# A change to a kernel

A Trainium2 kernel in Tile. Each change is traced through the code before it is run; then its result is given, and at the end why.

## The inputs

From the reference program:

~~~python
D_MODEL = 1024
BATCH = 1
SEQ = 512
DEPTH = 1
PLE_DIM = 256
RMS_EPS = 1e-6
ROPE_THETA = 10000.0
RET_HEADS = 8
RET_DK = D_MODEL // RET_HEADS
RET_DV = 2 * RET_DK
RET_CHUNK = 128
RET_QK_W = RET_HEADS * RET_DK
RET_V_W = RET_HEADS * RET_DV
NSA_HEADS = 16
NSA_GROUPS = 2
NSA_HPG = NSA_HEADS // NSA_GROUPS
NSA_DH = 64
NSA_Q_W = NSA_HEADS * NSA_DH
NSA_KV_W = NSA_GROUPS * NSA_DH
NSA_GATE_W = 3 * NSA_HEADS
CMP_LEN = 32
CMP_STRIDE = 16
CMP_HIDDEN = 256
SEL_BLOCK = 64
SEL_TOPN = 8
WINDOW = 512
NSA_QBLOCK = 64
FORCE_SCORE = 1e6
NEG_INF = -1e30
MLP_HIDDEN = 4 * D_MODEL
IN_SPLITS = [RET_QK_W, RET_QK_W, RET_V_W, RET_V_W, NSA_Q_W] + [NSA_KV_W] * 6 + [NSA_GATE_W]
D_IN = sum(IN_SPLITS)
kernel_name = "hybrid_retention_nsa_gated_block"
_drawn_inputs = setup_inputs
def setup_inputs(seed: int = 0) -> dict:
    key = jax.random.key(seed)
    ks = jax.random.split(key, 24)
    nrm = lambda k, shape, fan_in: jax.random.normal(k, shape, jnp.float32) * (fan_in ** -0.5)
    gain = lambda k, shape: 1.0 + 0.02 * jax.random.normal(k, shape, jnp.float32)
    L = DEPTH
    offs = jax.random.randint(ks[2], (BATCH, 1), 0, 1024, dtype=jnp.int32)
    return {
        "x": jax.random.normal(ks[0], (BATCH, SEQ, D_MODEL), jnp.float32),
        "p": jax.random.normal(ks[1], (DEPTH, BATCH, SEQ, PLE_DIM), jnp.float32),
        "positions": offs + jnp.arange(SEQ, dtype=jnp.int32)[None, :],
        "norm_mix_g": gain(ks[3], (L, D_MODEL)),
        "w_in": nrm(ks[4], (L, D_MODEL, D_IN), D_MODEL),
        "ret_gn_g": gain(ks[5], (L, RET_V_W)),
        "w_ret_o": nrm(ks[6], (L, RET_V_W, D_MODEL), RET_V_W),
        "cmp_pe_k": 0.1 * jax.random.normal(ks[7], (L, CMP_LEN, NSA_DH), jnp.float32),
        "cmp_k_w1": nrm(ks[8], (L, CMP_LEN * NSA_DH, CMP_HIDDEN), CMP_LEN * NSA_DH),
        "cmp_k_w2": nrm(ks[9], (L, CMP_HIDDEN, NSA_DH), CMP_HIDDEN),
        "cmp_pe_v": 0.1 * jax.random.normal(ks[10], (L, CMP_LEN, NSA_DH), jnp.float32),
        "cmp_v_w1": nrm(ks[11], (L, CMP_LEN * NSA_DH, CMP_HIDDEN), CMP_LEN * NSA_DH),
        "cmp_v_w2": nrm(ks[12], (L, CMP_HIDDEN, NSA_DH), CMP_HIDDEN),
        "w_nsa_o": nrm(ks[13], (L, NSA_Q_W, D_MODEL), NSA_Q_W),
        "w_merge_gate": nrm(ks[14], (L, D_MODEL, 2 * D_MODEL), D_MODEL),
        "w_out": nrm(ks[15], (L, D_MODEL, D_MODEL), D_MODEL),
        "norm_mlp_g": gain(ks[16], (L, D_MODEL)),
        "w_mlp_up": nrm(ks[17], (L, D_MODEL, MLP_HIDDEN), D_MODEL),
        "w_mlp_down": nrm(ks[18], (L, MLP_HIDDEN, D_MODEL), MLP_HIDDEN),
        "norm_ple_g": gain(ks[19], (L, D_MODEL)),
        "w_ple_gate": nrm(ks[20], (L, D_MODEL, D_MODEL), D_MODEL),
        "w_ple_proj": nrm(ks[21], (L, PLE_DIM, D_MODEL), PLE_DIM),
        "norm_final_g": gain(ks[22], (D_MODEL,)),
    }
def setup_inputs(seed=0):
    import zlib
    import numpy as np
    out = dict(_drawn_inputs(seed))
    spreads = {}
    factors = {'norm_mix_g': 4.362,
     'ret_gn_g': 8.0,
     'cmp_pe_k': 22.559,
     'cmp_pe_v': 30.16,
     'norm_mlp_g': 12.611,
     'norm_ple_g': 200.0,
     'norm_final_g': 22.487,
     'w_ple_gate': 21.688,
     'p': 8.0,
     'w_ple_proj': 8.0}
    for name, (base, spread) in spreads.items():
        noise = np.random.default_rng([zlib.crc32(name.encode()), seed]).standard_normal(out[name].shape)
        drawn = base * np.exp(spread * noise) if base else spread * noise
        out[name] = __import__('jax').numpy.asarray(drawn.astype(out[name].dtype))
    for name, factor in factors.items():
        out[name] = (out[name] * factor).astype(out[name].dtype)
    return out
~~~

## The kernel

This version passes the check below. Parts that the changes do not touch are left out, as marked.

~~~python
from contextlib import ExitStack
import numpy as np
import concourse.bass as bass
import concourse.tile as tile
from concourse import mybir
F32 = mybir.dt.float32
F32R = mybir.dt.float32r
I32 = mybir.dt.int32
AF = mybir.ActivationFunctionType
ALU = mybir.AluOpType
AX = mybir.AxisListType
PSUM = bass.MemoryType.PSUM
P = 128
S = 512
D = 1024
KT = D // P
NH = 8
NQ = 4
EPS = 1e-6
NEG = -1e30
GELU_C = 0.7978845608028654
MAGIC = 1.5 * 2.0**23
MAGIC_HI = 1.5 * 2.0**33
TWO_PI_1 = 6.28125
TWO_PI_2 = 0.00193500518798828125
# ... lines 26 to 33 stand in the diff
        self.src, self.n, self.width = src, n, width
        self.raw, self.hi, self.lo = None, {}, {}
    def parts(self, c0=0, c1=None):
        return [(self, i) for i in range(c0 // self.width, -(-(c1 or self.n) // self.width))] if self.width else [(self, 0)]
    def cols(self, c0, c1):
        i = c0 // self.width
# ... lines 40 to 47 stand in the diff
    a, b = list(a), list(b)
    while a or b:
        if not b or (a and ca / ta <= cb / tb):
            ca += a[0].cost
            out.append(a.pop(0))
        else:
            cb += b[0].cost
            out.append(b.pop(0))
    return out
# ... lines 57 to 59 left out
def _layer_kernel(ctx, tc, a, out):
    nc = tc.nc
    pe, act, dve, pool, sp = nc.tensor, nc.scalar, nc.vector, nc.gpsimd, nc.sync
    ctx.enter_context(tc.manual_schedule())
    open_pools = {}
    P_ = {}
    def open_(name, **kw):
        g = tc.tile_pool(name=name, reuse_waits="tile", **kw)
        P_[name] = g.__enter__()
        open_pools[name] = g
        return P_[name]
    def close(*names):
        for n in names:
            open_pools.pop(n).__exit__(None, None, None)
    const = open_("const", bufs=1)
    wp = open_("wp", bufs=2)
    sm = open_("sm", bufs=2)
    dram = open_("dram", bufs=1, space=bass.MemoryType.DRAM)
    psp = open_("psp", bufs=1, space=PSUM)
    def bank(tag, shape=(P, S)):
        return psp.tile(list(shape), F32, tag=tag, name="ps_" + tag, bufs={"s": 2, "t": 2}.get(tag, 1))
    psp.tile([P, 2 * S], F32, tag="s", name="ps_s", bufs=2)
    order, pieces_ = [], []
    deferred = []
    done, issued = set(), [0]
    def issue(p):
        if p.raw is None:
            assert pieces_[issued[0]] is p
# ... lines 88 to 104 stand in the diff
    def used(p):
        done.add(p)
        while issued[0] < len(pieces_) and (issued[0] < 3 or pieces_[issued[0] - 3] in done):
            issue(pieces_[issued[0]])
    def defer(fn):
        deferred.append(fn)
    def run(items):
        for it in items:
            order.extend(it.parts)
        for p, _ in order:
            if p not in pieces_:
                pieces_.append(p)
        n = 0
        for it in items:
            for _ in it.parts:
                split(n)
# ... lines 121 to 134 stand in the diff
            if it.post:
                it.post()
    def mm3(ps, sh, sl, mh, ml, first, last):
        pe.matmul(ps, sh, mh, start=first, stop=False)
        pe.matmul(ps, sh, ml, start=False, stop=False)
        pe.matmul(ps, sl, mh, start=False, stop=last)
    def dense(tag, pieces, xs, post, nsub=2, off=0):
        st = {}
        get, nk = xs
        mats = [(pieces[(k + off) // 8], (k + off) % 8 * P, k) for k in range(nk)]
        its, seen = [], set()
        for part in np.array_split(np.arange(nk), nsub):
            mine = [mats[i] for i in part]
            new = []
            for p, c, _ in mine:
                for q in p.parts(c, c + P):
                    if q not in seen:
                        seen.add(q)
                        new.append(q)
            def go(mine=mine):
                if "ps" not in st:
                    st["ps"] = bank(tag)
                x = get()
                for p, c, k in mine:
                    mm3(st["ps"], *p.cols(c, c + P), *x[k], k == 0, k == nk - 1)
# ... lines 160 to 182 stand in the diff
    gains = const.tile([P, 40], F32, name="gains")
    ident = cst[:, C_ID : C_ID + P]
    ident_r = const.tile([P, P], F32R, name="ident_r")
    mask_r = const.tile([P, 256], F32R, name="mask_r")
    ones = const.tile([P, P], F32, name="ones")
# ... lines 188 to 217 stand in the diff
        open_("kv", bufs=1)
        kv = P_["kv"]
        T["kc1"] = [kv.tile([P, 32 + 2 * S], F32R, name=f"kc1_{g}") for g in range(2)]
        T["kc2"] = [kv.tile([P, 32 + 2 * S], F32R, name=f"kc2_{g}") for g in range(2)]
        T["vcat"] = kv.tile([P, 2, 2, NQ, 128], F32R, name="vcat")
        T["vcmp"] = kv.tile([64, 2, 128], F32R, name="vcmp")
        hp = open_("h", bufs=1, side="right")
        T["h"] = [(hp.tile([P, S], F32R, name=f"h_hi{k}"), hp.tile([P, S], F32R, name=f"h_lo{k}")) for k in range(KT)]
        nx = open_("nx", bufs=1, side="right")
        T["cos_n"] = nx.tile([P, S], F32, name="cos_n")
        T["sin_n"] = nx.tile([P, S], F32, name="sin_n")
# ... lines 229 to 309 stand in the diff
        dve.stream_shuffle(t2, ps, HALF_SHUFFLE)
# ... lines 311 to 318 stand in the diff
            pv = T["nv"][t]
            vv = pv[:, 0:256].rearrange("p (r g d) -> p r g d", r=2, g=2)
            act.activation(vcat[:, :, :, t, 0:64], vv, AF.Copy)
            act.activation(gate[:, t, :], pv[:, 256:NV], AF.Tanh, scale=0.5)
# ... lines 323 to 328 stand in the diff
            w = w_nv[k // 3].cols(k % 3 * NV, (k % 3 + 1) * NV)
# ... lines 330 to 338 stand in the diff
        T["pes"] = n1.tile([P, 2, 16], F32, name="pes")
        T["w2"] = n1.tile([P, 2, 2, 128], F32, name="w2")
        sp.dma_start(T["pes"], a["cmp_pe"])
# ... lines 342 to 348 stand in the diff
            for hf in range(2):
                win = T["dup"][i][:, g, 16 * hf : 16 * hf + 496].rearrange("p (n j s) -> p j n s", j=8, s=2)[:, :, :, 0]
                dve.tensor_tensor(
                    T["blk"][i][:, 8 * hf : 8 * hf + 8, 31 * g : 31 * g + 31],
                    win,
                    T["pes"][:, i, 8 * hf : 8 * hf + 8].unsqueeze(2).broadcast_to([P, 8, 31]),
                    op=ALU.add,
                )
    def post_vc(ps):
        for g in range(2):
            r_ = slice(64 * g, 64 * g + 64)
            act.activation(T["dup"][1][0:64, g, :], ps[r_], AF.Copy)
            act.activation(T["dup"][1][64:128, g, 0 : S - 1], ps[r_, 1:], AF.Copy)
# ... lines 362 to 371 stand in the diff
            dve.tensor_tensor(t1, t1, t2, op=ALU.add)
            for g in range(2):
                r_ = slice(64 * g, 64 * g + 64)
                o_ = slice(64 * (1 - g), 64 * (1 - g) + 64)
                src = t1[r_].rearrange("p (b j) -> p b j", b=NQ)
                d1 = T["kc1"][g][:, 32:].rearrange("p (b r j) -> p b r j", b=NQ, r=2)[:, :, br, :]
                d2 = T["kc2"][g][:, 32:].rearrange("p (b r j) -> p b r j", b=NQ, r=2)[:, :, br, :]
# ... lines 379 to 387 stand in the diff
    def compress(i):
        w1 = [Piece(a["cmp_w1"][i, c], width=0) for c in range(4)]
        st = {}
        its = []
# ... lines 392 to 398 stand in the diff
            def post(c=c):
                if c < 3:
# ... lines 401 to 415 stand in the diff
                pe.transpose(st["pt"][:, k, 0:62], st["gl"][0:62, k * P : (k + 1) * P], ident[0:62, 0:62])
        def turned():
            st["ht"] = P_["n1"].tile([P, 2, 64], F32, tag="ht", name="ht")
            dve.tensor_copy(st["ht"][:, :, 0:62], st["pt"][:, :, 0:62])
        its.append(Item(0.3, turn, turned))
        def second():
            p2 = st["p2"] = bank("t", (P, 2, 64))
            ht = st["ht"]
            if i == 0:
                for k in range(2):
                    pe.matmul(p2[:, 0, 0:62], T["w2"][:, 0, k, :], ht[:, k, 0:62], start=k == 0, stop=k == 1)
            else:
                for g in range(2):
                    for k in range(2):
                        pe.matmul(p2[0:31, g, :], ht[:, k, 31 * g : 31 * g + 31], T["w2"][:, 1, k, 0:64], start=k == 0, stop=k == 1)
        def store():
# ... lines 432 to 440 left out
            else:
# ... lines 442 to 445 left out
                act.activation(vcmp[32:64], vcmp[0:32].bitcast(F32), AF.Copy)
        its.append(Item(0.3, second, store))
        return its
    def ret_start():
        open_("rt", bufs=1, side="right")
# ... lines 451 to 458 stand in the diff
            rw = P_["rw"]
            t1 = rw.tile([P, S], F32, tag="t1", name="rope1")
            t2 = rw.tile([P, S], F32, tag="t2", name="rope2")
            cos, sin = T["cos_r"], T["sin_r"]
            dve.tensor_tensor(t1, ps, cos, op=ALU.mult)
# ... lines 464 to 470 stand in the diff
        def dec():
            R[h]["sil"] = P_["rw"].tile([P, 2, S], F32, tag="sil", name="sil", bufs=2)
        its.append(Item(0, dec))
        for e in range(2):
# ... lines 475 to 481 stand in the diff
            vh = P_["rw"].tile([P, NQ, 256], F32R, tag="vh", name="vh")
# ... lines 483 to 492 stand in the diff
                    R[h]["pv"] = [bank("d", (P, 2, 256)), bank("v", (P, 2, 256))]
                if k2 == 2:
                    R[h]["dec"] = P_["rw"].tile([P, S], F32, tag="dec", name="dec")
                    sp.dma_start(R[h]["dec"], a["decay"][h])
                for t in range(NQ):
                    q = slice(t * P, (t + 1) * P)
                    for k in (2 * k2, 2 * k2 + 1):
# ... lines 500 to 507 stand in the diff
        r["in"] = []
        its = []
        def inner(m2):
            def go():
                r["pi"] = [bank("t"), bank("t")]
                for i in range(2):
# ... lines 514 to 516 left out
                    mm3(r["pi"][i][:, : S - mb * P], kh[:, c], kl[:, c], qh[:, mb * P :], ql[:, mb * P :], True, True)
            def post():
                for i in range(2):
                    mb = 2 * m2 + i
# ... lines 521 to 527 stand in the diff
            po = r["po"] = bank("s", (P, NQ, 256))
            vh, vl = r["v"]
            for nb in range(NQ):
                for mb in range(nb + 1):
# ... lines 532 to 534 left out
        def post():
            po = r["po"]
            mv = sm.tile([P, NQ, 2], F32, tag="mv", name="mv")
            bs = sm.tile([P, NQ, 6], F32, tag="bs", name="bs")
            for nb in range(NQ):
                dve.bn_stats(bs[:, nb, :], po[:, nb, :])
            for nb in range(NQ):
# ... lines 542 to 551 stand in the diff
            for nb in range(NQ):
                for e in range(2):
                    pe.transpose(r["pt"][:, e, nb * P : (nb + 1) * P], r["on"][:, nb, e * P : (e + 1) * P], ident)
        def gated():
            r["ret"] = []
            for e in range(2):
                t = P_["rw"].tile([P, S], F32, tag="t4", name="gated", bufs=2)
                g = G_GN + 2 * h + e
                dve.scalar_tensor_tensor(t, r["pt"][:, e, :], gains[:, g : g + 1], r["sil"][:, e, :], op0=ALU.mult, op1=ALU.mult)
# ... lines 561 to 567 stand in the diff
    def ret_out(pr):
        its = []
        for n2 in range(KT // 2):
            p = Piece(a["w_ret_o"][pr, n2])
            for i in range(2):
                n = 2 * n2 + i
                def post(ps, n=n):
                    o = T["o_ret"][:, n, :]
                    if pr == 0:
                        act.activation(o, ps, AF.Copy)
                    else:
# ... lines 579 to 603 stand in the diff
    def post_q(quad, pr):
        def post(ps):
            if pr == 0:
# ... lines 607 to 610 left out
            for o in range(2):
                r_ = slice(64 * o, 64 * o + 64)
                o_ = slice(64 * (1 - o), 64 * (1 - o) + 64)
                act.activation(qc[r_, 2 * pr + o, :], t1[r_], AF.Copy, scale=0.125)
                dve.scalar_tensor_tensor(qc[o_, 2 * pr + o, :], t1[r_], 0.125, qc[r_, 2 * pr + o, :].bitcast(F32), op0=ALU.mult, op1=ALU.subtract)
        return post
# ... lines 617 to 625 stand in the diff
        open_("aw", bufs=1, side="right")
    add(Item(0, att_start))
    nsa_t = [None] * 4
    class Unit:
        def __init__(self, quad, qt):
            self.quad, self.qt, self.g = quad, qt, quad // 2
            self.qs = slice(qt * P, (qt + 1) * P)
            self.nk = (qt + 1) * P
            self.blocks = [(kb, br) for kb in range(qt + 1) for br in range(2)]
            if qt == 3:
                self.spans, self.base = [(0, 512, 32), (512, 1024, 544)], 0
            else:
                self.spans, self.base = [(224, 512, 0)] + ([(512, 512 + 256 * qt, 288)] if qt else []), 256
            self.t, self.pt = {}, {}
# ... lines 640 to 761 left out
        steps = []
# ... lines 763 to 772 left out
        post = [[] for _ in range(length + 8)]
# ... lines 774 to 792 left out
    slots = []
    carry = []
    for u, nxt in zip([None] + units, units + [None]):
        steps, post = window(u, nxt)
        while len(carry) < len(post):
            carry.append([])
        for k, st in enumerate(steps):
# ... lines 800 to 811 left out
    for _ in range(50):
# ... lines 813 to 818 left out
    for (st, po), c in zip(slots, costs):
# ... lines 820 to 841 left out
        def post_m(ps, n=n):
# ... lines 843 to 857 left out
        T["rb1"] = xp.tile([P, S], F32, name="rb1")
# ... lines 859 to 861 left out
        hi, lo = T["gx"][n]
        x = T["x1"][n]
        gc = gains[:, g + n : g + n + 1]
        act.activation(hi, x, AF.Copy, scale=gc)
        dve.scalar_tensor_tensor(lo, x, gc, hi.bitcast(F32), op0=ALU.mult, op1=ALU.subtract)
        if n == 0:
            T[acc] = P_["ew"].tile([P, S], F32, tag="acc", name="acc")
            act.activation(T[acc], x, AF.Square)
        else:
            sq = P_["ew"].tile([P, S], F32, tag="sq", name="sq")
# ... lines 872 to 877 left out
        def post_x(ps, n=n):
# ... lines 879 to 886 left out
            t = P_["ew"].tile([P, S], F32, tag="t1", name="relu")
            dve.scalar_tensor_tensor(t, ps, 0.0, T["rb1"], op0=ALU.max, op1=ALU.mult)
# ... lines 889 to 895 left out
    def down(hf, n):
        def post(ps):
            x = T["x1"][n]
            dve.tensor_tensor(x, ps, x, op=ALU.add)
            if hf == 1:
# ... lines 901 to 914 stand in the diff
    items += sum((down(1, n) for n in range(KT)), [])
    def ple_start():
        close("hid")
# ... lines 918 to 935 left out
    pw = {}
# ... lines 937 to 939 left out
        ew = P_["ew"]
        th = ew.tile([P, S], F32, tag="t1", name="pth")
        act.activation(th, pw[nh][t], AF.Tanh, scale=T["rh"][:, t : t + 1])
        dve.scalar_tensor_tensor(th, th, 1.0, T["ppf"][:, t, f], op0=ALU.add, op1=ALU.mult)
        dve.scalar_tensor_tensor(x2, th, 0.5, x2, op0=ALU.mult, op1=ALU.add)
        sq = ew.tile([P, S], F32, tag="sq", name="sq")
        act.activation(sq, x2, AF.Square, accum_out=T["ss2"][:, t, nh : nh + 1])
# ... lines 947 to 956 left out
    def ple(nh, c):
        p = Piece(a["w_ple_gate"][nh, c])
        its = []
        for kk in range(2):
            for t in range(NQ):
                def go(kk=kk, t=t):
                    if c == kk == t == 0:
                        pw[nh] = [bank(x) for x in ("d", "v", "s", "s")]
                    q = slice(t * P, (t + 1) * P)
                    k = 2 * c + kk
                    mm3(pw[nh][t], T["gx"][k][0][:, q], T["gx"][k][1][:, q], *p.cols(kk * S, (kk + 1) * S), k == 0, k == KT - 1)
                last = c == 3 and kk == 1
# ... lines 969 to 975 stand in the diff
    run(items)
    close("fp", "ew", "xp", "psp", "dram", "sm", "wp", "const")
def _tiles(w):
# ... lines 979 to 983 left out
def _constants():
# ... lines 985 to 990 left out
    for qt in range(NQ):
        seen = 16 * n[None, :] + 31 <= (qt * P + i)[:, None]
        c[:, C_CADD + 32 * qt : C_CADD + 32 * qt + 32] = np.where(seen, 0.0, NEG)
        if qt == 0:
            c[:, C_C01 : C_C01 + 32] = seen
    def inv(dim):
# ... lines 997 to 1005 stand in the diff
    return c, decay.astype(np.float32)
def layout(x, p, positions, norm_mix_g, w_in, ret_gn_g, w_ret_o, cmp_pe_k, cmp_k_w1, cmp_k_w2, cmp_pe_v, cmp_v_w1, cmp_v_w2,
           w_nsa_o, w_merge_gate, w_out, norm_mlp_g, w_mlp_up, w_mlp_down, norm_ple_g, w_ple_gate, w_ple_proj, norm_final_g):
# ... lines 1009 to 1011 left out
    rq, rk, rv, rg, nq, kc, vc, ksl, vsl, kw, vw, ng = (w[:, s:e] for s, e in zip(col[:-1], col[1:]))
# ... lines 1013 to 1015 left out
    def cols(v):
        return v.reshape(-1, P).T
# ... lines 1018 to 1023 left out
    ident = np.arange(64)
# ... lines 1025 to 1037 left out
        "w_nsa": _tiles(np.concatenate([rot(kc), vc, rot(ksl), rot(kw), rot(nq)], 1))[0],
# ... lines 1039 to 1064 left out
~~~

## The check

Each version is built for the chip and then run in the instruction-level simulator with its race detector on. The run must end, and the outputs must be finite and agree with the reference within bounds. A version can fail by a data race, a semaphore race, a deadlock, NaN or inf, wrong values, a read of memory that it has not written, or a refusal by the build. The simulator fills memory that was never written with NaN and refuses most reads of bytes that still belong to an earlier tile. Tile gives a tile its slot at its first write; tiles of one tag take their slots in the order in which the code first writes them, while other ready work may be reordered; a deadlock over slots is found when the kernel is built. The race detector takes semaphore waits and drains, with what follows from them, as order. Queue order serves between TensorE's matmuls and transposes, except in the row-tile case below; on another engine it does not order a compute instruction's write after an earlier compute instruction's read, whatever the distance. It also counts as data races, when nothing orders them, two engines on one PSUM bank and 32-partition quadrant, reads included; two matmuls from different row tiles of one tiling mode into one bank and quadrant; and two Pool instructions in which different Q7 cores both read or both write the same 16 partitions, the cores being counted from each operand's start partition. A wait on an engine's compute instruction covers its earlier compute instructions. Most reads of SBUF or PSUM bytes last written under another tensor's name are refused, padding included.

## Change 1, to the kernel above

~~~diff
--- before.py
+++ after.py
@@ -26,8 +26,8 @@
 TWO_PI_3 = 6.283185307179586 - TWO_PI_1 - TWO_PI_2
 HALF_SHUFFLE = [(j + 16) % 32 for j in range(32)]
 C_ID, C_MASK, C_CADD, C_C01 = 0, 128, 384, 512
-C_INVR, C_SGNR, C_INVN, C_SGNN = 544, 545, 546, 547
-C_COLS = 548
+C_INVR, C_SGNR, C_INVN, C_SGNN = 544, 545, 547, 548
+C_COLS = 550
 G_MIX, G_MLP, G_PLE, G_GN = 0, 8, 16, 24
 class Piece:
     def __init__(self, src, n=1024, width=512):
@@ -40,8 +40,9 @@
         c = slice(c0 - i * self.width, c1 - i * self.width)
         return self.hi[i][:, c], self.lo[i][:, c]
 class Item:
-    def __init__(self, cost, pe=None, post=None, parts=()):
+    def __init__(self, cost, pe=None, post=None, parts=(), look=None):
         self.cost, self.pe, self.post, self.parts = cost, pe, post, tuple(parts)
+        self.look = (4 - len(self.parts) if self.parts else 0) if look is None else look
 def weave(a, b):
     ta, tb = sum(i.cost for i in a) or 1, sum(i.cost for i in b) or 1
     out, ca, cb = [], 0.0, 0.0
@@ -88,17 +89,17 @@
             issued[0] += 1
             p.raw = wp.tile([P, p.n], F32, tag="raw", name="raw", bufs=3)
             sp.dma_start(p.raw, p.src)
-    def split(n):
-        if n >= len(order):
-            return
+    def split(n, low=True):
         p, i = order[n]
         issue(p)
-        if p.width and i not in p.hi:
-            c = slice(i * p.width, min((i + 1) * p.width, p.n))
-            w = c.stop - c.start
-            p.hi[i] = wp.tile([P, w], F32R, tag="hi", name="hi", bufs=4)
+        if not p.width:
+            return
+        c = slice(i * p.width, min((i + 1) * p.width, p.n))
+        if i not in p.hi:
+            p.hi[i] = wp.tile([P, c.stop - c.start], F32R, tag="hi", name="hi", bufs=4)
             act.activation(p.hi[i], p.raw[:, c], AF.Copy)
-            p.lo[i] = wp.tile([P, w], F32R, tag="lo", name="lo", bufs=4)
+        if low and i not in p.lo:
+            p.lo[i] = wp.tile([P, c.stop - c.start], F32R, tag="lo", name="lo", bufs=4)
             dve.tensor_tensor(p.lo[i], p.raw[:, c], p.hi[i].bitcast(F32), op=ALU.subtract)
             if c.stop == p.n:
                 used(p)
@@ -121,14 +122,14 @@
                 n += 1
             if it.pe:
                 it.pe()
-            if it.parts:
-                for j in range(n, n + 4 - len(it.parts)):
-                    if j < len(order) and not order[j][0].width:
-                        break
-                    split(j)
-                for p, _ in it.parts:
-                    if not p.width:
-                        used(p)
+            for p, _ in it.parts:
+                if not p.width:
+                    used(p)
+            ahead, j = it.look, n
+            while ahead and j < len(order) and order[j][0].raw:
+                ahead -= bool(order[j][0].width)
+                split(j, ahead > 0)
+                j += 1
             if it.pe and it.cost > 0.25:
                 for fn in [deferred.pop(0) for _ in range(len(deferred))]:
                     fn()
@@ -160,23 +161,36 @@
             fin = (lambda: post(st["ps"])) if part[-1] == nk - 1 else None
             its.append(Item(0.65 * len(mine), go, fin, new))
         return its
-    def rsqrt(v, n, tag):
-        t = sm.tile([P, n], I32, tag=tag + "t", name="rs_t")
+    def rsqrt(v, n, tag, eng=dve):
         yi = sm.tile([P, n], I32, tag=tag + "y", name="rs_y")
         q = sm.tile([P, n], F32, tag=tag + "q", name="rs_q")
+        r = sm.tile([P, n], F32, tag=tag + "r", name="rs_r")
         y = yi.bitcast(F32)
-        dve.tensor_single_scalar(t, v.bitcast(I32), 1, op=ALU.logical_shift_right)
-        dve.tensor_scalar(yi, t, -1.0, float(0x5F3759DF), op0=ALU.mult, op1=ALU.add)
-        for _ in range(3):
-            dve.tensor_tensor(q, y, y, op=ALU.mult)
-            dve.scalar_tensor_tensor(q, q, -0.5, v, op0=ALU.mult, op1=ALU.mult)
-            dve.scalar_tensor_tensor(y, q, 1.5, y, op0=ALU.add, op1=ALU.mult)
+        dve.tensor_scalar(yi, v.bitcast(I32), -0.5, float(0x5F3759DF), op0=ALU.mult, op1=ALU.add)
+        def then(o, x, c, op, z):
+            if eng is pool:
+                eng.tensor_single_scalar(x, x, c, op=op)
+                eng.tensor_tensor(o, x, z, op=ALU.mult)
+            else:
+                eng.scalar_tensor_tensor(o, x, c, z, op0=op, op1=ALU.mult)
+        eng.tensor_tensor(q, y, y, op=ALU.mult)
+        eng.tensor_tensor(q, q, v, op=ALU.mult)
+        eng.tensor_scalar(r, q, 0.375, -1.25, op0=ALU.mult, op1=ALU.add)
+        eng.tensor_tensor(r, r, q, op=ALU.mult)
+        then(y, r, 1.875, ALU.add, y)
+        eng.tensor_tensor(q, y, y, op=ALU.mult)
+        then(q, q, -0.5, ALU.mult, v)
+        then(y, q, 1.5, ALU.add, y)
         return y
-    def parts(pool_, t, tag, name, **kw):
+    def parts(pool_, t, tag, name, late=False, **kw):
         hi = pool_.tile(list(t.shape), F32R, tag=tag + "h", name=name + "h", **kw)
         lo = pool_.tile(list(t.shape), F32R, tag=tag + "l", name=name + "l", **kw)
         act.activation(hi, t, AF.Copy)
-        dve.tensor_tensor(lo, t, hi.bitcast(F32), op=ALU.subtract)
+        low = lambda: dve.tensor_tensor(lo, t, hi.bitcast(F32), op=ALU.subtract)
+        if late:
+            defer(low)
+        else:
+            low()
         return hi, lo
     T = {"blk": {}}
     cst = const.tile([P, C_COLS], F32, name="cst")
@@ -188,30 +202,29 @@
     half_pi = const.tile([P, 1], F32, name="half_pi")
     gate = const.tile([P, NQ, 48], F32, name="gate")
     pp_dram = dram.tile([P, NQ, D], F32, name="pp_dram")
-    def token_rstd(acc, tag):
+    def token_rstd(accs, tag):
         def sums():
             ps = bank("t")
             for t in range(NQ):
-                pe.matmul(ps[:, 2 * t : 2 * t + 2], T[acc][:, t * P : (t + 1) * P], ones[:, 0:2], start=True, stop=True)
+                for i, acc in enumerate(accs):
+                    pe.matmul(ps[:, 2 * t : 2 * t + 2], T[acc][:, t * P : (t + 1) * P], ones[:, 0:2], start=i == 0, stop=i == len(accs) - 1)
             T["ss"] = ps
         def after():
             v = sm.tile([P, NQ], F32, tag=tag + "v", name="v")
             dve.tensor_scalar(v, T["ss"][:, 0 : 2 * NQ].rearrange("p (t o) -> p t o", o=2)[:, :, 0], 1.0 / D, EPS, op0=ALU.mult, op1=ALU.add)
             T[tag] = rsqrt(v, NQ, tag)
         return Item(0.3, sums, after)
-    def over_partitions(tag, dst, tmp):
-        def diag():
-            dg = P_[tmp].tile([P, NQ, P], F32, tag="diag", name="dg", bufs=1)
-            for t in range(NQ):
-                dve.tensor_scalar_mul(dg[:, t, :], ident, T[tag][:, t : t + 1])
-            T["dg"] = dg
+    def over_partitions(tag, dst):
         def go():
             T["bc"] = bank("t")
-            pe.matmul(T["bc"], ones, T["dg"].rearrange("p t q -> p (t q)"), start=True, stop=True)
-        return Item(0, None, diag), Item(0.9, go, lambda: act.activation(dst(), T["bc"], AF.Copy))
+            for t in range(NQ):
+                pe.matmul(T["bc"][:, t * P : (t + 1) * P], T[tag][:, t : t + 1].broadcast_to([P, P]), ident, start=True, stop=True)
+        return Item(0.9, go, lambda: act.activation(dst(), T["bc"], AF.Copy))
     items = []
     add = items.append
     w_pp = [Piece(a["w_ple_proj"][i]) for i in range(2)]
+    NV = 304
+    w_nv = [Piece(a["w_nvg"][:, 3 * c : min(3 * c + 3, KT), :].rearrange("p k n -> p (k n)"), NV * min(3, KT - 3 * c), NV) for c in range(3)]
     def start():
         open_("oret", bufs=1)
         T["o_ret"] = P_["oret"].tile([P, KT, S], F32, name="o_ret")
@@ -229,81 +242,106 @@
         ap = open_("a0", bufs=1, side="right")
         open_("nw", bufs=1, side="right")
         pT = ap.tile([P, 2, S], F32, name="pT")
-        sp.dma_start(pT, a["pT"])
-        issue(w_pp[0])
         xT = T["xT"] = ap.tile([P, KT, S], F32, name="xT")
-        sp.dma_start(xT[:, 0:2, :], a["xT"][:, 0:2, :])
+        for k in range(2):
+            sp.dma_start(pT[:, k, :], a["pT"][:, k, :])
+            if k == 0:
+                issue(w_pp[0])
+        for k in range(0, KT, 2):
+            sp.dma_start(xT[:, k : k + 2, :], a["xT"][:, k : k + 2, :])
         issue(w_pp[1])
-        for k in range(2, KT, 2):
-            sp.dma_start(xT[:, k : k + 2, :], a["xT"][:, k : k + 2, :])
         sp.dma_start(cst, a["consts"])
         sp.dma_start(gains, a["gains"])
-        T["pos_i"] = P_["nw"].tile([P, S], I32, tag="t1", name="pos_i")
-        sp.dma_start(T["pos_i"], a["positions"].broadcast_to([P, S]))
+        T["pos_i"] = P_["nw"].tile([P, S // 2], I32, tag="t1", name="pos_i")
+        load_positions(T["pos_i"])
         pool.memset(ones, 1.0)
         pool.memset(half_pi, float(np.float32(np.pi / 2)))
-        p_hi, p_lo = T["p"] = parts(ap, pT, "p", "p")
+        T["p"] = [parts(ap, pT[:, k, :], f"p{k}", "p") for k in range(2)]
         T["acc"] = ap.tile([P, S], F32, name="acc")
+        T["rb"] = ap.tile([P, S], F32, name="rb")
     def square_x(k):
         sq = T["acc"] if k == 0 else P_["a0"].tile([P, S], F32, tag="sq", name="sq", bufs=2)
         act.activation(sq, T["xT"][:, k, :], AF.Square)
         if k:
             dve.tensor_tensor(T["acc"], T["acc"], sq, op=ALU.add)
     add(Item(0, start))
+    def squares_b():
+        b = T["acc_b"] = P_["a0"].tile([P, S], F32, name="acc_b")
+        sq = P_["a0"].tile([P, S], F32, tag="sq_b", name="sq_b")
+        for d, k in ((b, KT - 2), (sq, KT - 1)):
+            pool.tensor_tensor(d, T["xT"][:, k, :], T["xT"][:, k, :], op=ALU.mult)
+        pool.tensor_tensor(b, b, sq, op=ALU.add)
+    add(Item(0, None, squares_b))
     for nh in range(2):
         for t in range(NQ):
             def go(nh=nh, t=t):
-                p_hi, p_lo = T["p"]
                 w = w_pp[nh]
                 T["pp"] = bank(("d", "v")[t % 2])
                 q = slice(t * P, (t + 1) * P)
                 for k in range(2):
-                    mm3(T["pp"], p_hi[:, k, q], p_lo[:, k, q], *w.cols(k * S, (k + 1) * S), k == 0, k == 1)
+                    mm3(T["pp"], T["p"][k][0][:, q], T["p"][k][1][:, q], *w.cols(k * S, (k + 1) * S), k == 0, k == 1)
             def post(nh=nh, t=t):
-                sb = P_["a0"].tile([P, S], F32, tag="pps", name="pp_sb", bufs=3)
-                act.activation(sb, T["pp"], AF.Copy)
+                sb = P_["a0"].tile([P, S], F32, tag="pps", name="pp_sb", bufs=8)
+                if nh == 0 and t % 2:
+                    dve.tensor_copy(sb, T["pp"])
+                else:
+                    act.activation(sb, T["pp"], AF.Copy)
                 sp.dma_start(pp_dram[:, t, nh * S : (nh + 1) * S], sb)
-                k = 4 * nh + t
-                if k < 4:
-                    square_x(k)
-                elif k == 4:
-                    for i in range(4, 8):
-                        square_x(i)
-            add(Item(1.3, go, post, w_pp[nh].parts() if t == 0 else ()))
-    add(token_rstd("acc", "n0"))
-    diag, bc = over_partitions("n0", lambda: T["rb"], "a0")
-    def rb0():
-        T["rb"] = P_["a0"].tile([P, S], F32, name="rb")
-    add(Item(0, rb0))
-    add(diag)
+                if nh == 0 and t < 3:
+                    square_x(2 * t)
+                    square_x(2 * t + 1)
+            early = {(0, 0): w_pp[0].parts(), (0, 2): w_pp[1].parts(), (1, 1): [(w_nv[0], 0), (w_nv[0], 1)]}
+            add(Item(1.3, go, post, early.get((nh, t), ()), 0))
+            if (nh, t) == (1, 0):
+                bc = over_partitions("n0", lambda: T["rb"])
+                add(token_rstd(("acc", "acc_b"), "n0"))
+    def make_h(k):
+        if k < KT:
+            t = T["ht", k] = P_["a0"].tile([P, S], F32, tag="ht", name="ht", bufs=3)
+            dve.scalar_tensor_tensor(t, T["xT"][:, k, :], gains[:, G_MIX + k : G_MIX + k + 1], T["rb"], op0=ALU.mult, op1=ALU.mult)
+            act.activation(T["h"][k][0], t, AF.Copy)
+        if k:
+            dve.tensor_tensor(T["h"][k - 1][1], T["ht", k - 1], T["h"][k - 1][0].bitcast(F32), op=ALU.subtract)
     add(bc)
-    def make_h():
+    add(Item(0, None, lambda: make_h(0)))
+    add(Item(0, None, lambda: make_h(1)))
+    hs = (lambda: T["h"], KT)
+    def table(pool_, name, ci, cs, tmp):
+        H = S // 2
+        def first():
+            ang, kk, kh = T[name] = tmp()
+            dve.tensor_copy(kk, T["pos_i"])
+            dve.tensor_scalar_mul(ang, kk, cst[:, ci : ci + 1])
+            dve.tensor_scalar(kk, ang, float(1.0 / (2 * np.pi)), MAGIC, op0=ALU.mult, op1=ALU.add)
+            dve.tensor_scalar_add(kk, kk, -MAGIC)
+            dve.tensor_scalar_add(kh, kk, MAGIC_HI)
+            dve.tensor_scalar_add(kh, kh, -MAGIC_HI)
+            dve.tensor_tensor(kk, kk, kh, op=ALU.subtract)
+        def second():
+            ang, kk, kh = T[name]
+            for c in (TWO_PI_1, TWO_PI_2, TWO_PI_3):
+                dve.scalar_tensor_tensor(ang, kh, -c, ang, op0=ALU.mult, op1=ALU.add)
+                dve.scalar_tensor_tensor(ang, kk, -c, ang, op0=ALU.mult, op1=ALU.add)
+            dve.tensor_scalar(ang, ang, -3.1415925, 3.1415925, op0=ALU.max, op1=ALU.min)
+        def ends():
+            ang, kk, kh = T[name]
+            act.activation(kk, ang, AF.Abs)
+            for o in range(2):
+                r_ = slice(64 * o, 64 * o + 64)
+                for i in range(2):
+                    x_ = slice(64 * i, 64 * i + 64)
+                    c_ = slice(H * i, H * i + H)
+                    act.activation(T["sin_" + name][r_, c_], ang[x_], AF.Sin, scale=cst[x_, cs + o : cs + o + 1])
+                    act.activation(T["cos_" + name][r_, c_], kk[x_], AF.Sin, bias=half_pi[x_], scale=-1.0)
+        return [Item(0, None, f) for f in (first, second, ends)]
+    def load_positions(t):
+        for i in range(2):
+            sp.dma_start(t[64 * i : 64 * i + 64], a["positions"][:, i * (S // 2) : (i + 1) * (S // 2)].broadcast_to([64, S // 2]))
+    table_n = table("nw", "n", C_INVN, C_SGNN, lambda: [P_["nw"].tile([P, S // 2], F32, tag=f"tb{i}", name="tb") for i in range(3)])
+    table_r = table("rw", "r", C_INVR, C_SGNR, lambda: [P_["rw"].tile([P, S // 2], F32, tag="t3", name="tb_a"), *(P_["rw"].tile([P, S // 2], F32, tag="t4", name="tb_b", bufs=2) for i in range(2))])
+    def round_consts():
         act.activation(ident_r, ident, AF.Copy)
         act.activation(mask_r, cst[:, C_MASK : C_MASK + 256], AF.Copy)
-        for k in range(KT):
-            t = P_["a0"].tile([P, S], F32, tag="ht", name="ht", bufs=2)
-            dve.scalar_tensor_tensor(t, T["xT"][:, k, :], gains[:, G_MIX + k : G_MIX + k + 1], T["rb"], op0=ALU.mult, op1=ALU.mult)
-            act.activation(T["h"][k][0], t, AF.Copy)
-            dve.tensor_tensor(T["h"][k][1], t, T["h"][k][0].bitcast(F32), op=ALU.subtract)
-    add(Item(0, None, make_h))
-    hs = (lambda: T["h"], KT)
-    def tables(pool_, tags, cos, sin, ci, cs):
-        pw = P_[pool_]
-        ang, kk, kh = (pw.tile([P, S], F32, tag=x, name="tb_" + x) for x in tags)
-        dve.tensor_copy(kk, T["pos_i"])
-        dve.tensor_scalar_mul(ang, kk, cst[:, ci : ci + 1])
-        dve.tensor_scalar(kk, ang, float(1.0 / (2 * np.pi)), MAGIC, op0=ALU.mult, op1=ALU.add)
-        dve.tensor_scalar_add(kk, kk, -MAGIC)
-        dve.tensor_scalar_add(kh, kk, MAGIC_HI)
-        dve.tensor_scalar_add(kh, kh, -MAGIC_HI)
-        dve.tensor_tensor(kk, kk, kh, op=ALU.subtract)
-        for c in (TWO_PI_1, TWO_PI_2, TWO_PI_3):
-            dve.scalar_tensor_tensor(ang, kh, -c, ang, op0=ALU.mult, op1=ALU.add)
-            dve.scalar_tensor_tensor(ang, kk, -c, ang, op0=ALU.mult, op1=ALU.add)
-        dve.tensor_scalar(ang, ang, -3.1415925, 3.1415925, op0=ALU.max, op1=ALU.min)
-        act.activation(sin(), ang, AF.Sin, scale=cst[:, cs : cs + 1])
-        act.activation(kk, ang, AF.Abs)
-        act.activation(cos(), kk, AF.Sin, bias=half_pi, scale=-1.0)
     def rope_nsa(ps, pool_, tag="nr"):
         t1 = P_[pool_].tile([P, S], F32, tag=tag + "1", name="nr1")
         t2 = P_[pool_].tile([P, S], F32, tag=tag + "2", name="nr2")
@@ -311,8 +349,6 @@
         dve.tensor_tensor(t1, ps, T["cos_n"], op=ALU.mult)
         dve.tensor_tensor(t2, t2, T["sin_n"], op=ALU.mult)
         return t1, t2
-    NV = 304
-    w_nv = [Piece(a["w_nvg"][:, 3 * c : min(3 * c + 3, KT), :].rearrange("p k n -> p (k n)"), NV * min(3, KT - 3 * c), NV) for c in range(3)]
     def post_nv():
         vcat = T["vcat"]
         for t in range(NQ):
@@ -323,6 +359,7 @@
             dve.tensor_tensor(vcat[:, :, :, t, 64:128], vv, vcat[:, :, :, t, 0:64].bitcast(F32), op=ALU.subtract)
         dve.tensor_scalar(gate, gate, 0.5, 0.5, op0=ALU.mult, op1=ALU.add)
     for k in range(KT):
+        add(Item(0, None, lambda k=k: make_h(k + 2) if k + 2 <= KT else None))
         def go(k=k):
             if k == 0:
                 T["nv"] = [bank(x, (P, NV)) for x in ("d", "v", "s", "s")]
@@ -330,9 +367,7 @@
             for t in range(NQ):
                 q = slice(t * P, (t + 1) * P)
                 mm3(T["nv"][t], T["h"][k][0][:, q], T["h"][k][1][:, q], *w, k == 0, k == KT - 1)
-        add(Item(1.5, go, post_nv if k == KT - 1 else None, w_nv[k // 3].parts(k % 3 * NV, (k % 3 + 1) * NV)))
-        if k == 2:
-            add(Item(0, None, lambda: tables("nw", ("tb1", "tb2", "tb3"), lambda: T["cos_n"], lambda: T["sin_n"], C_INVN, C_SGNN)))
+        add(Item(1.5, go, post_nv if k == KT - 1 else None, w_nv[k // 3].parts(k % 3 * NV, (k % 3 + 1) * NV) if k > 1 else (), 2))
     def cmp_start():
         n1 = open_("n1", bufs=1)
         T["dup"] = [n1.tile([P, 2, S], F32, name=f"dup{i}") for i in range(2)]
@@ -342,7 +377,7 @@
         sp.dma_start(T["w2"], a["cmp_w2"])
         for x in T["dup"]:
             pool.memset(x[64:128, :, S - 1 : S], 0.0)
-    add(Item(0, None, lambda: (close("nw", "a0"), cmp_start())))
+    add(Item(0, None, cmp_start))
     def blocks(i):
         T["blk"][i] = P_["n1"].tile([P, 16, 64], F32, tag="blk", name="blk")
         for g in range(2):
@@ -362,10 +397,11 @@
         blocks(1)
     def post_kc(ps):
         t1, t2 = rope_nsa(ps, "nx")
+        dve.tensor_tensor(t1, t1, t2, op=ALU.add)
         for g in range(2):
             r_ = slice(64 * g, 64 * g + 64)
-            dve.tensor_tensor(T["dup"][0][0:64, g, :], t1[r_], t2[r_], op=ALU.add)
-            dve.tensor_tensor(T["dup"][0][64:128, g, 0 : S - 1], t1[r_, 1:], t2[r_, 1:], op=ALU.add)
+            act.activation(T["dup"][0][0:64, g, :], t1[r_], AF.Copy)
+            act.activation(T["dup"][0][64:128, g, 0 : S - 1], t1[r_, 1:], AF.Copy)
     def post_key(br):
         def post(ps):
             t1, t2 = rope_nsa(ps, "nx")
@@ -379,9 +415,10 @@
                 act.activation(d1[r_], src, AF.Copy)
                 act.activation(d1[o_], src, AF.Copy)
                 dve.tensor_tensor(d2[r_], src, d1[r_].bitcast(F32), op=ALU.subtract)
-                dve.tensor_tensor(d2[o_], src, d1[r_].bitcast(F32), op=ALU.subtract)
+                pool.tensor_tensor(d2[o_], src, d1[r_].bitcast(F32), op=ALU.subtract)
         return post
-    items += dense("t", [Piece(a["w_nsa"][1])], hs, post_vc)
+    vc = dense("t", [Piece(a["w_nsa"][1])], hs, post_vc)
+    items += [vc[0]] + table_n[:2] + [vc[1], table_n[2], Item(0, None, round_consts), Item(0, lambda: close("nw", "a0"))]
     items += dense("t", [Piece(a["w_nsa"][0])], hs, post_kc)
     items += dense("d", [Piece(a["w_nsa"][2])], hs, post_key(0))
     items += dense("v", [Piece(a["w_nsa"][3])], hs, post_key(1))
@@ -392,7 +429,7 @@
         for c in range(4):
             def go(c=c):
                 if c == 0:
-                    st["pc"] = bank("t")
+                    st["pc"] = bank("st"[i])
                 for j in range(4):
                     jj = 4 * c + j
                     pe.matmul(st["pc"][0:62, 0:256], T["blk"][i][:, jj, 0:62], w1[c].raw[:, j * 256 : (j + 1) * 256], start=jj == 0, stop=jj == 15)
@@ -401,15 +438,19 @@
                     return
                 n1 = P_["n1"]
                 pc = st["pc"][0:62, 0:256]
-                sq = n1.tile([64, 256], F32, tag="gl1", name="gl1")
-                gl = n1.tile([64, 256], F32, tag="gl2", name="gl2")
+                sq = st["sq"] = n1.tile([64, 256], F32, tag="gl1", name="gl1")
                 act.activation(sq[0:62], pc, AF.Square)
                 dve.tensor_scalar(sq[0:62], sq[0:62], 0.044715, 1.0, op0=ALU.mult, op1=ALU.add)
                 dve.tensor_tensor(sq[0:62], sq[0:62], pc, op=ALU.mult)
-                act.activation(sq[0:62], sq[0:62], AF.Tanh, scale=GELU_C)
-                dve.scalar_tensor_tensor(gl[0:62], sq[0:62], 1.0, pc, op0=ALU.add, op1=ALU.mult)
-                st["gl"] = gl
+                if i == 1:
+                    blocks(0)
             its.append(Item(1.7, go, post, w1[c].parts()))
+        def gelu():
+            sq = st["sq"]
+            gl = st["gl"] = P_["n1"].tile([64, 256], F32, tag="gl2", name="gl2")
+            act.activation(sq[0:62], sq[0:62], AF.Tanh, scale=GELU_C)
+            dve.scalar_tensor_tensor(gl[0:62], sq[0:62], 1.0, st["pc"][0:62, 0:256], op0=ALU.add, op1=ALU.mult)
+        its.append(Item(0, None, gelu))
         def turn():
             st["pt"] = bank("t", (P, 2, 64))
             for k in range(2):
@@ -451,8 +492,8 @@
         rw = open_("rw", bufs=1, side="right")
         T["cos_r"] = rw.tile([P, S], F32, name="cos_r")
         T["sin_r"] = rw.tile([P, S], F32, name="sin_r")
-        T["pos_i"] = rw.tile([P, S], I32, tag="t4", name="pos_i", bufs=2)
-        sp.dma_start(T["pos_i"], a["positions"].broadcast_to([P, S]))
+        T["pos_i"] = rw.tile([P, S // 2], I32, tag="dec", name="pos_i")
+        load_positions(T["pos_i"])
     R = [dict() for _ in range(NH)]
     def rope_ret(h, which):
         def post(ps):
@@ -464,7 +505,7 @@
             dve.tensor_tensor(t2[0:64], ps[64:128], sin[64:128], op=ALU.mult)
             dve.tensor_tensor(t2[64:128], ps[0:64], sin[0:64], op=ALU.mult)
             dve.tensor_tensor(t1, t1, t2, op=ALU.add)
-            R[h][which] = parts(rw, t1, "r" + which, "r" + which)
+            R[h][which] = parts(rw, t1, "r" + which, "r" + which, late=True)
         return post
     def head_dense(h):
         its = []
@@ -475,7 +516,7 @@
             def post_g(ps, e=e):
                 th = P_["rw"].tile([P, S], F32, tag="t3", name="th")
                 act.activation(th, ps, AF.Tanh, scale=0.5)
-                dve.scalar_tensor_tensor(R[h]["sil"][:, e, :], th, 1.0, ps, op0=ALU.add, op1=ALU.mult)
+                defer(lambda: dve.scalar_tensor_tensor(R[h]["sil"][:, e, :], th, 1.0, ps, op0=ALU.add, op1=ALU.mult))
             its += dense("dv"[e], [Piece(a["w_ret_qkg"][h, 2 + e])], hs, post_g)
         wv = [Piece(a["w_ret_v"][h, c]) for c in range(2)]
         def post_v():
@@ -483,10 +524,12 @@
             vl = P_["rw"].tile([P, NQ, 256], F32R, tag="vl", name="vl")
             for i in range(2):
                 act.activation(vh[:, 2 * i : 2 * i + 2, :], R[h]["pv"][i], AF.Copy)
-            for i in range(2):
-                o2 = slice(2 * i, 2 * i + 2)
-                dve.tensor_tensor(vl[:, o2, :], R[h]["pv"][i], vh[:, o2, :].bitcast(F32), op=ALU.subtract)
             R[h]["v"] = vh, vl
+            def low():
+                for i in range(2):
+                    o2 = slice(2 * i, 2 * i + 2)
+                    dve.tensor_tensor(vl[:, o2, :], R[h]["pv"][i], vh[:, o2, :].bitcast(F32), op=ALU.subtract)
+            defer(low)
         for k2 in range(4):
             def go(k2=k2):
                 if k2 == 0:
@@ -500,8 +543,8 @@
                         w = wv[k // 4].cols(k % 4 * 256, (k % 4 + 1) * 256)
                         mm3(R[h]["pv"][t // 2][:, t % 2, :], T["h"][k][0][:, q], T["h"][k][1][:, q], *w, k == 0 and t % 2 == 0, k == KT - 1 and t % 2 == 1)
             its.append(Item(2.6, go, post_v if k2 == 3 else None, [(wv[k2 // 2], k2 % 2)]))
-        its += dense("d", [Piece(a["w_ret_qkg"][h, 0])], hs, rope_ret(h, "q"))
-        its += dense("v", [Piece(a["w_ret_qkg"][h, 1])], hs, rope_ret(h, "k"))
+        its += dense("t", [Piece(a["w_ret_qkg"][h, 0])], hs, rope_ret(h, "q"))
+        its += dense("t", [Piece(a["w_ret_qkg"][h, 1])], hs, rope_ret(h, "k"))
         return its
     def head_core(h):
         r = R[h]
@@ -521,7 +564,7 @@
                     n = S - mb * P
                     t = P_["rw"].tile([P, S], F32, tag="t4", name="inn", bufs=2)
                     dve.tensor_tensor(t[:, :n], r["pi"][i][:, :n], r["dec"][:, :n], op=ALU.mult)
-                    r["in"].append(parts(P_["rw"], t[:, :n], f"in{mb}", "in"))
+                    r["in"].append(parts(P_["rw"], t[:, :n], f"in{mb}", "in", late=True))
             return Item(0.8, go, post)
         its += [inner(0), inner(1)]
         def go():
@@ -542,10 +585,12 @@
                 dve.bn_aggr(mv[:, nb, :], bs[:, nb, :])
             ve = sm.tile([P, NQ], F32, tag="ve", name="ve")
             dve.tensor_scalar_add(ve, mv[:, :, 1], EPS)
-            rs = rsqrt(ve, NQ, "gn")
+            rs = rsqrt(ve, NQ, "gn", pool)
             on = r["on"] = P_["rw"].tile([P, NQ, 256], F32, tag="on", name="on")
-            for nb in range(NQ):
-                dve.tensor_scalar(on[:, nb, :], po[:, nb, :], mv[:, nb, 0:1], rs[:, nb : nb + 1], op0=ALU.subtract, op1=ALU.mult)
+            def normed():
+                for nb in range(NQ):
+                    dve.tensor_scalar(on[:, nb, :], po[:, nb, :], mv[:, nb, 0:1], rs[:, nb : nb + 1], op0=ALU.subtract, op1=ALU.mult)
+            defer(normed)
         its.append(Item(3.3, go, post))
         def turn():
             r["pt"] = bank("s", (P, 2, S))
@@ -561,7 +606,7 @@
                 hi = P_["rt"].tile([P, S], F32R, tag=f"rth{h % 2}{e}", name="rth")
                 lo = P_["rt"].tile([P, S], F32R, tag=f"rtl{h % 2}{e}", name="rtl")
                 act.activation(hi, t, AF.Copy, scale=0.5)
-                dve.scalar_tensor_tensor(lo, t, 0.5, hi.bitcast(F32), op0=ALU.mult, op1=ALU.subtract)
+                defer(lambda lo=lo, hi=hi, t=t: dve.scalar_tensor_tensor(lo, t, 0.5, hi.bitcast(F32), op0=ALU.mult, op1=ALU.subtract))
                 r["ret"].append((hi, lo))
         its.append(Item(0.9, turn, gated))
         return its
@@ -579,25 +624,34 @@
                         dve.tensor_tensor(o, ps, o, op=ALU.add)
                 its += dense("dv"[i], [p], (lambda: R[2 * pr]["ret"] + R[2 * pr + 1]["ret"], 4), post, 1, off=4 * i)
         return its
-    def mixed(dense_items, core_items):
-        o, core, n = [], list(core_items), 0
+    def mixed(dense_items, core_items, at=(2, 3, 5, 8)):
+        o, core, n = [], dict(zip(at, core_items)), 0
         for it in dense_items:
             o.append(it)
             if it.cost > 2:
                 n += 1
-                if core and n % 2 == 0:
-                    o.append(core.pop(0))
-        return o + core
-    def table_r():
-        tables("rw", ("t1", "t2", "t3"), lambda: T["cos_r"], lambda: T["sin_r"], C_INVR, C_SGNR)
+                if n in core:
+                    o.append(core.pop(n))
+        return o + list(core.values())
     d0 = head_dense(0)
     items.append(Item(0, ret_start))
-    items.append(Item(0, None, table_r))
-    cmp_items = compress(1) + [Item(0, None, lambda: blocks(0))] + compress(0)
-    items += weave(d0, cmp_items)
-    add(Item(0, lambda: close("n1")))
+    c1, c0 = compress(1), compress(0)
+    steps = [[x] for x in c1[:5] + c0[:1] + c1[5:6] + c0[1:2] + c1[6:] + c0[2:]]
+    for it in d0:
+        add(it)
+        if it.cost > 2:
+            if steps:
+                items += steps.pop(0)
+            if table_r:
+                add(table_r.pop(0))
     for h in range(1, NH):
-        items += mixed(head_dense(h), head_core(h - 1))
+        its = mixed(head_dense(h), head_core(h - 1))
+        if h == 1:
+            i = [i for i, it in enumerate(its) if it.cost > 2]
+            for k, st in reversed(list(enumerate(steps))):
+                its[i[2 * k] + 1 : i[2 * k] + 1] = st
+            its.append(Item(0, lambda: close("n1")))
+        items += its
         if h % 2 == 0:
             items += ret_out(h // 2 - 1)
     q_cat = [None] * 4
@@ -617,9 +671,9 @@
     def q_items(i, tag):
         return dense(tag, [Piece(a["w_nsa"][4 + i])], hs, post_q(i // 2, i % 2))
     add(Item(0, lambda: open_("qa", bufs=2)))
-    items += mixed(sum((q_items(i, "dv"[i % 2]) for i in range(4)), []), head_core(NH - 1))
+    items += mixed(sum((q_items(i, "dv"[i % 2]) for i in range(4)), []), head_core(NH - 1), (2, 3, 5, 7))
     add(Item(0, lambda: (close("rw"), open_("qb", bufs=3))))
-    items += weave(ret_out(3), sum((q_items(i, "tt"[i % 2]) for i in range(4, 8)), []))
+    items += weave(sum((q_items(i, "tt"[i % 2]) for i in range(4, 8)), []), ret_out(3))
     def att_start():
         close("rt", "nx")
         T["g_nsa"] = open_("gn", bufs=1).tile([P, KT, S], F32, name="g_nsa")
@@ -901,14 +955,14 @@
                 gained(n, G_PLE, "acc2")
         ps_ = [Piece(a["w_mlp_down"][hf, n, c]) for c in range(2)]
         return dense(("d", "v", "s", "s")[n % 4], ps_, (lambda: [hid[hf, i] for i in range(16)], 16), post, 4)
-    diag, bc = over_partitions("n1", lambda: T["rb1"], "ew")
+    bc = over_partitions("n1", lambda: T["rb1"])
     ups = [up(0, i) for i in range(16)]
     posts = []
     for u in ups[:2]:
         posts.append(u[-1].post)
         u[-1].post = None
     add(Item(0, lambda: (close("mp"), open_("hid", bufs=1, side="right"))))
-    items += ups[0] + [token_rstd("acc1", "n1"), diag] + ups[1] + [bc, Item(0, None, posts[0]), Item(0, None, posts[1])]
+    items += ups[0] + [token_rstd(("acc1",), "n1")] + ups[1] + [bc, Item(0, None, posts[0]), Item(0, None, posts[1])]
     items += sum(ups[2:], [])
     items += sum((down(0, n) for n in range(KT)), [])
     items += sum((up(1, i) for i in range(16)), [])
@@ -969,7 +1023,7 @@
                 its.append(Item(0.65, go, (lambda t=t: finish(nh, t)) if last else None, [(p, kk)] if t == 0 else ()))
         return its
     items += weave(ple(0, 0) + ple(0, 1), turns[:4])
-    items += [token_rstd("acc2", "n2"), Item(0, None, rhalf)]
+    items += [token_rstd(("acc2",), "n2"), Item(0, None, rhalf)]
     items += weave(ple(0, 2) + ple(0, 3), turns[4:])
     for c in range(4):
         items += ple(1, c)
@@ -997,9 +1051,10 @@
         e = np.arange(0, dim, 2, dtype=np.float32) / np.float32(dim)
         return (10000.0 ** -(e.astype(np.float64))).astype(np.float32)
     c[:, C_INVR] = inv(128)[i % 64]
-    c[:, C_SGNR] = np.where(i < 64, 1.0, -1.0)
+    c[:, C_SGNR] = 1.0
+    c[:, C_SGNR + 1] = -1.0
     c[:, C_INVN] = inv(64)[(i % 64) // 32 * 16 + i % 16]
-    c[:, C_SGNN] = np.where(i % 32 < 16, -1.0, 1.0)
+    c[:, C_SGNN] = c[:, C_SGNN + 1] = np.where(i % 32 < 16, -1.0, 1.0)
     m = np.arange(P)[:, None]
     j = np.arange(S)[None, :]
     decay = np.stack([np.where(j >= m, (1.0 - 2.0 ** (-5.0 - h)) ** np.maximum(j - m, 0), 0.0) * 128**-0.5 for h in range(NH)])
~~~

### Trace

1. The diff in order.
 - Constants: two sign columns per table, `C_COLS` 550.
 - `Item.look`, `split(n, low)` and the lookahead in `run`: tags "raw" (3 slots), "hi" and "lo" (4 each).
 - `rsqrt`: shorter, with a Pool form. `parts(late=True)` defers the low half.
 - `token_rstd` takes a list; `over_partitions` multiplies a broadcast column by `ident`.
 - `start`: half-width positions, `acc_b` on Pool, "pps" 8 slots, "ht" 3 slots, early `w_nv` parts.
 - `make_h(k)` per k; `table` split into three items; `table_r` on rw tags "t3", "t4", "t4"; `pos_i` on tag "dec".
 - `post_kc`, `post_key`: halves moved to ACT and Pool.
 - `compress`: bank "s" or "t", separate `gelu`.
 - `head_dense`: deferred lows, q and k on bank "t". `head_core`: deferred lows and `normed`.
 - `mixed(at=...)`, the d0/compress/table interleave, the order of `ret_out(3)`.

2. Sign columns. `C_SGNR`=545 and 546, `C_INVN`=547, `C_SGNN`=548 and 549 fill 550 columns. `cs + o` reads 545/546 and 548/549, all written by `_constants`. Closed.

3. Can the lookahead overrun four "hi" slots? Parts 0 to 3 are `w_pp`. At (1,1), parts 4 and 5 take slots 0 and 1, last read at (0,3). After go(0) with look 2, part 6 takes slot 2 and part 7 (hi only) slot 3, and `w_pp[1]` is finished. At k=3 the next count is 8; part 9 takes slot 1, whose part 5 was read by go(1). A later one-part item using part m splits up to m+3, which takes the slot of m-1, already read. Raw slots move on only after the final `low` split. Closed.

4. `make_h`. Items 0 and 1 write hi 0, hi 1 and lo 0. Before go(0), `make_h(2)` writes hi 2 and lo 1; before go(7), k+2=9 does nothing, while lo 7 came from `make_h(8)` before go(6). "ht" keeps k-1 and k live in three slots. Closed.

5. `token_rstd(("acc","acc_b"))`. `squares_b` covers k=6 and 7; `square_x` covers 0 to 5 at t=0, 1, 2. The two matmuls per column pair run start then stop with no other group between, so the cleared bits hurt no open sum. Closed.

6. `rsqrt`. The bit pattern times -0.5 plus the constant matches shift and negate to within fp32 rounding; a cubic step and then a Newton step follow. The seed stays on DVE and the Pool form has only SBUF operands. `ve` and `yi` are SBUF tiles, so the rule that GpSimd has no PSUM access is kept.

7. Deferred lows. Head h's q low is flushed after the pe of the first k item at the latest. The k low is flushed in the next head's dense item 1, and `inner(0)` comes after item 2. `inner` lows are flushed at items 3 and 4, before `po` after item 5. `normed` is flushed at item 6, before `turn` after item 8. For head 7, `gated` after item 7 is flushed at item 8, before `close("rw")`. Closed.

8. Deferred PSUM reads. In heads 1 to 7, `post_g` for e=1 reads bank "v" in a DVE instruction traced after item 5's first writes to the new "v". Does that cycle? PE waits for that DVE instruction. It needs only `th` and the old bank, and the low splits before it need hi slots read at items 3 and 4. No return to PE, so DVE gets through. Closed.

9. Banks in d0. "t" is taken by pc1 after item 1, pt1 after item 7, q at item 9, p2 after item 9 and k at item 11. Each earlier owner has been read by then. `compress(0)` holds one "s" from after item 6 to `gelu`; the other "s" stays free. Closed.

10. Table n. Tags "tb0" to "tb2" belong to it alone, "t1" in nw holds `pos_i`, and the pools close after `ends`. Closed.

11. Table r. `table("rw", ...)` returns three items, and `first` runs `T[name] = tmp()`, which takes `ang` on rw tag "t3". That tag has no bufs argument and the pool is `open_("rw", bufs=1, ...)`, so one slot. The d0 loop is `add(it)`; then, when `it.cost > 2`, a step and `add(table_r.pop(0))`. d0 is `dec` (cost 0), then `dense("d", ..., post_g)` as two items of 0.65*4=2.6, and so on. The order is:
 - item 1, step, `first`: DVE writes `ang` in "t3";
 - item 2, whose post is `post_g` for e=0: `th = P_["rw"].tile(..., tag="t3")`, then `act.activation(th, ps, AF.Tanh, scale=0.5)`;
 - step, `second`: DVE reads and rewrites `ang`;
 - item 3, step, `ends`: `act.activation(kk, ang, AF.Abs)` and `AF.Sin` from `ang[x_]`.

12. Can `th` obtain the slot? Its first write is the ACT Tanh at item 2. The single slot is held by `ang` until its last accessor, the Sin activations in `ends`. Those are ACT instructions traced after the Tanh. The kernel enters `tc.manual_schedule()`, so each engine's order is the code's. The Trainium skill gives ScalarE a strict FIFO queue. The Tanh waits for Sin, and Sin stands behind the Tanh. That is a closed cycle on one engine.

13. Does another line break it? "t4" has two slots and no other user this early. "t3" has no second buffer, and the old `tables` ran as one item, ending before item 1. The one-item shape closed this overlap; splitting it over items 1 to 3 opens it. Unlike step 8, where the late reader sat on another engine, here the waiter and the releaser share ACT.

14. Remaining places. `pos_i` on "dec" is read only in `first`, before the `dec` load at k2=2. The h==1 insertion puts `turn` after dense 1 and `second` after dense 3, before `close("n1")`. In the approximate SBUF total, a0 with nw is about 66 KiB and the sum near 198 KiB, under 208 KiB. In `post_key`, Pool reads two inputs both starting at `r_`, and writes SBUF. No second fault is seen.

15. Weighing. The slot cycle on rw "t3" does not depend on timing and would be met when slots are assigned at build. Only a builder that moved ACT's `ends` ahead of the Tanh despite the manual schedule would escape. The forecast is a deadlock over that slot.

Verdict before the run: it deadlocks (chance of passing: 13 in 100).

### Result

The version deadlocked.

~~~text
DeadlockException: Deadlock detected!
Tile th_787 (needed by I-788, InstActivation from kernel.py::518) is waiting for a slot of tag 't3' of pool 'rw' (bufs=1); all of that tag's slots are held by tb_a_763.
Tile raw_861 (needed by I-862, InstDMACopy from kernel.py::91) is waiting for a slot of tag 'raw' (without tag= or offset=, a tile's tag is its name) of pool 'wp' (bufs=3); all of that tag's slots are held by raw_795, raw_828, raw_859.
If the tiles on a line above must be live at the same time, raise bufs= for their tag or give some of them another tag.
  line 1116, in kernel: with tile.TileContext(nc) as tc:
~~~

## Trying a fix

Steps 11 to 13 found it: th_787 is `post_g`'s `th`, tb_a_763 is table r's `ang`, and 't3' has bufs=1. The raw_861 line likely only follows from the stalled ACT queue. `ang` needs a slot idle until `ends`; "t1" waits for `rope_ret`.

~~~diff
--- before.py
+++ after.py
@@ -339,5 +339,5 @@
             sp.dma_start(t[64 * i : 64 * i + 64], a["positions"][:, i * (S // 2) : (i + 1) * (S // 2)].broadcast_to([64, S // 2]))
     table_n = table("nw", "n", C_INVN, C_SGNN, lambda: [P_["nw"].tile([P, S // 2], F32, tag=f"tb{i}", name="tb") for i in range(3)])
-    table_r = table("rw", "r", C_INVR, C_SGNR, lambda: [P_["rw"].tile([P, S // 2], F32, tag="t3", name="tb_a"), *(P_["rw"].tile([P, S // 2], F32, tag="t4", name="tb_b", bufs=2) for i in range(2))])
+    table_r = table("rw", "r", C_INVR, C_SGNR, lambda: [P_["rw"].tile([P, S // 2], F32, tag="t1", name="tb_a"), *(P_["rw"].tile([P, S // 2], F32, tag="t4", name="tb_b", bufs=2) for i in range(2))])
     def round_consts():
         act.activation(ident_r, ident, AF.Copy)
~~~

`ends` is traced after d0's item 3, and the first `rope_ret` tile on "t1" comes after item 10, so ACT no longer waits on itself. The tag already exists at full width, so no space is added. A hidden risk is the Pool work: `post_key` now writes half the partitions with cores counted from another start than the full-width `rsqrt`, and an ordering wait between them is not certain. A pass is somewhat likelier than not. Chance of passing: 62 in 100.

The patched version passed the check.

The run confirms that moving `ang` to "t1" removes both lines of the message, so the raw line was a consequence; the Pool worry of the forecast did not show. The patched version was not run on a chip. The patch cures the fault for the check. It keeps the three-item table and adds a wait only from `rope_ret`'s first tile to `ends`, which comes seven dense items earlier. The printed code shows no second place to mend.

## Why change 1 failed

The rule comes from the message and the code: a one-slot tag must not be requested again ahead of its holder's last access on the same engine, when `tc.manual_schedule()` keeps that engine in code order. Before the change `tables` also used "t3", but ran as one item before d0, so its last reader was traced ahead of the first `th`.

On a chip. The build stops while the instructions are being ordered, so no program exists and nothing reaches a chip.

The trace in hindsight. The forecast of a deadlock was right. Steps 11 and 12 decided it, and both hold: the order of the items and the wait between two ScalarE instructions. Step 14's sum near 198 KiB rests partly on left-out tiles. The questions on the "v" bank in step 8, the lookahead in step 3 and the banks in step 9 are settled for the simulator by the patched version, which keeps those lines. Two side remarks are too broad, without effect on the verdict. In step 7, the k low of heads 2, 4 and 6 is flushed in the first item of `ret_out`, earlier than the step says. In step 3, the `width=0` pieces of `compress` have no `low` split: `run` marks them with `used(p)` after their matmuls. The trace named no second fault, and the patched version showed none in the check.

To carry over. When one block of work is split into items interleaved with other work, check each scratch tag it holds between them. Where the schedule keeps each engine in code order, the build deadlocks if an item in between first writes a new tile of a tag whose slots are all held, and the access that would free a slot comes later on the same engine or depends on work behind that write.
